# A change to a kernel

A Trainium2 kernel in Tile for eight cores. Each change is traced through the code before it is run; then its result is given, and at the end why.

## The inputs

From the reference program:

~~~python
D_MODEL = 1024
BATCH = 1
SEQ = 1024
DEPTH = 2
N_META = 16
CHUNK = 64
N_PAD = (-N_META) % CHUNK
DN_HEADS = 4
DN_HEAD_DIM = 128
DN_WIDTH = DN_HEADS * DN_HEAD_DIM
SC_GROUPS = 4
SC_WIDTH = D_MODEL - DN_WIDTH
MIX_WIDTH = DN_WIDTH + SC_WIDTH
DN_CONV = 3
SC_CONV = 3
D_FF = ((-(-8 * D_MODEL // 3) + 255) // 256) * 256
RMS_EPS = 1e-6
L2_EPS = 1e-6
IN_SIZES = (3 * DN_WIDTH, DN_WIDTH, 2 * DN_HEADS, 2 * DN_HEADS, SC_WIDTH, SC_WIDTH, SC_WIDTH)
IN_WIDTH = 4 * DN_WIDTH + 4 * DN_HEADS + 3 * SC_WIDTH
kernel_name = "hymba_gdn_shortconv_encoder"
_drawn_inputs = setup_float32
def setup_float32(seed: int = 0) -> dict:
    key = jax.random.key(0)
    ks = jax.random.split(key, 16)
    f32 = jnp.float32
    x = jax.random.normal(ks[0], (BATCH, SEQ, D_MODEL), f32)
    meta_tokens = jax.random.normal(ks[1], (N_META, D_MODEL), f32)
    norm1_w = 1.0 + 0.01 * jax.random.normal(ks[2], (DEPTH, D_MODEL), f32)
    w_in = jax.random.normal(ks[3], (DEPTH, D_MODEL, IN_WIDTH), f32) * D_MODEL ** -0.5
    conv_qkv_w = jax.random.normal(ks[4], (DEPTH, DN_CONV, 3 * DN_WIDTH), f32) * DN_CONV ** -0.5
    a_log = jnp.log(jax.random.uniform(ks[5], (DEPTH, 2, DN_HEADS), f32, minval=1.0, maxval=16.0))
    dt = jnp.exp(jax.random.uniform(ks[6], (DEPTH, 2, DN_HEADS), f32,
                                    minval=math.log(1e-3), maxval=math.log(1e-1)))
    dt_bias = dt + jnp.log(-jnp.expm1(-dt))
    dn_norm_w = 1.0 + 0.01 * jax.random.normal(ks[7], (DEPTH, DN_HEAD_DIM), f32)
    sc_conv_w = jax.random.normal(ks[8], (DEPTH, SC_CONV, SC_WIDTH), f32) * SC_CONV ** -0.5
    w_out = jax.random.normal(ks[9], (DEPTH, MIX_WIDTH, D_MODEL), f32) * MIX_WIDTH ** -0.5
    norm2_w = 1.0 + 0.01 * jax.random.normal(ks[10], (DEPTH, D_MODEL), f32)
    w_gate_up = jax.random.normal(ks[11], (DEPTH, D_MODEL, 2 * D_FF), f32) * D_MODEL ** -0.5
    w_down = jax.random.normal(ks[12], (DEPTH, D_FF, D_MODEL), f32) * D_FF ** -0.5
    final_norm_w = 1.0 + 0.01 * jax.random.normal(ks[13], (D_MODEL,), f32)
    return {"x": x, "meta_tokens": meta_tokens, "norm1_w": norm1_w, "w_in": w_in,
            "conv_qkv_w": conv_qkv_w, "a_log": a_log, "dt_bias": dt_bias,
            "dn_norm_w": dn_norm_w, "sc_conv_w": sc_conv_w, "w_out": w_out,
            "norm2_w": norm2_w, "w_gate_up": w_gate_up, "w_down": w_down,
            "final_norm_w": final_norm_w}
def setup_float32(seed=0):
    import zlib
    import numpy as np
    out = dict(_drawn_inputs(seed))
    spreads = {}
    factors = {'meta_tokens': 2.865,
     'norm1_w': 3.116,
     'dn_norm_w': 8.0,
     'norm2_w': 6.153,
     'final_norm_w': 5.486}
    for name, (base, spread) in spreads.items():
        noise = np.random.default_rng([zlib.crc32(name.encode()), seed]).standard_normal(out[name].shape)
        drawn = base * np.exp(spread * noise) if base else spread * noise
        out[name] = __import__('jax').numpy.asarray(drawn.astype(out[name].dtype))
    for name, factor in factors.items():
        out[name] = (out[name] * factor).astype(out[name].dtype)
    return out
def setup_inputs():
    return {k: jnp.asarray(v).astype(jnp.bfloat16) for k, v in setup_float32(0).items()}
~~~

## The kernel

This version passes the check below.

~~~python
import contextlib
import ml_dtypes
import numpy as np
import concourse.bass as bass
from concourse import mybir
ACT = mybir.ActivationFunctionType
ALU = mybir.AluOpType
BF = mybir.dt.bfloat16
F32 = mybir.dt.float32
ALLC = ("core_a", "core_b", "hbm")
GROUPS = [list(range(8))]
NT = 130
NO = 132
NB = 10
DQ = 4
DFF = 2816
EPS = 1e-6
def input_shard_spec():
    return {"x": (None, ALLC, None), "meta_tokens": (ALLC, None)}
def _tables():
    P, F = np.meshgrid(np.arange(128), np.arange(128), indexing="ij")
    core = np.zeros((8, 128, 268), np.float32)
    for r in range(8):
        isb = r >= 4
        core[r, :, 0:128] = (P >= F) if isb else (P <= F)
        core[r, :, 128:256] = (F <= P) if isb else (F >= P)
        core[r, :, 256] = 0.0 if isb else 1.0
        core[r, :, 257] = 1.0 if isb else 0.0
        core[r, :, 258:267] = 1
        core[r, 16:, 266] = 0
    fixed = np.zeros((128, 704), np.float32)
    fixed[:, 0:128] = P == F
    fixed[:, 128:256] = F > P
    for lv in range(7):
        b = 1 << lv
        m = -(((P // b) % 2 == 1) & (F // b == P // b - 1)).astype(np.float32) + (P == F)
        cols = [c for c in range(128) if (c // b) % 2 == 0]
        fixed[:, 256 + lv * 64:320 + lv * 64] = m[:, cols]
    return core, fixed.astype(ml_dtypes.bfloat16)
def kernel(tc, ins, outs):
    nc = tc.nc
    with contextlib.ExitStack() as es:
        _body(tc, nc, nc.vector, nc.scalar, nc.gpsimd, nc.tensor, ins, outs, es)
def _body(tc, nc, V, S, G, T, ins, outs, es):
    cp = es.enter_context(tc.sbuf_pool(name="cp", bufs=1))
    wp = es.enter_context(tc.sbuf_pool(name="wp", bufs=NB))
    sp = es.enter_context(tc.sbuf_pool(name="sp", bufs=2))
    pp = es.enter_context(tc.psum_pool(name="pp", bufs=5))
    pf = es.enter_context(tc.psum_pool(name="pf", bufs=3))
    pid = nc.partition_id()
    head = pid % 4
    isb_r = pid // 4
    core_n, fixed_n = _tables()
    def ps(shape, dt=F32):
        return pp.tile(shape, dt, name="ps", tag="ps")
    def pfl(shape, dt=F32):
        return pf.tile(shape, dt, name="pf", tag="pf")
    def ct(shape, dt, name, tag=None):
        return cp.tile(shape, dt, name=name, tag=tag or name)
    def order(later, earlier):
        tc.add_manual_dep(later.ins, earlier.ins.name,
                          mybir.DependencyInfo(mybir.DependencyClass.NoSync, mybir.DependencyReason.DATA),
                          reason="engine order")
    xt = ct([128, 1024], BF, "xt")
    ident_t = ct([128, 128], BF, "ident")
    fixed = ct([128, 576], BF, "fixed")
    core = ct([128, 268], F32, "core")
    mt = ct([2, 1024], BF, "mt")
    nrow = ct([16, 128], BF, "nrow")
    prow = ct([68, 128], BF, "prow")
    adt = ct([128, 2, 2], BF, "adt")
    ident_d = nc.inline_tensor(fixed_n[:, 0:128].copy(), name="ident_t")
    fixed_d = nc.inline_tensor(fixed_n[:, 128:].copy(), name="fixed_t")
    core_d = nc.inline_tensor(core_n, name="core_t")
    wba = [ct([128, 8, 16], BF, f"wba{l}") for l in range(2)]
    def load_wba(eng, l):
        eng.dma_start(out=wba[l][:], in_=ins["w_in"][l][:, 2048:2064].rearrange("(k p) c -> p k c", p=128))
    nc.sync.dma_start(out=ident_t[:], in_=ident_d[:, :])
    nc.sync.dma_start(out=xt[:], in_=ins["x"][0])
    nc.sync.dma_start(out=mt[:], in_=ins["meta_tokens"][:, :])
    nc.sync.dma_start(out=nrow[:], in_=ins["norm1_w"].rearrange("l (k p) -> (l k) p", p=128))
    load_wba(nc.sync, 0)
    nc.gpsimd.dma_start(out=core[:], in_=core_d[bass.ds(pid, 1)].rearrange("o p f -> p (o f)"))
    for j, nm in enumerate(("a_log", "dt_bias")):
        nc.gpsimd.dma_start(out=adt[:, j], in_=ins[nm].rearrange("l a b -> l (a b)").unsqueeze(0)[:, :, bass.ds(pid, 1)].rearrange("o l e -> o (l e)").broadcast_to([128, 2]))
    nc.gpsimd.dma_start(out=prow[50:68].unsqueeze(1), in_=ins["conv_qkv_w"].rearrange("l k (t h p) -> (l k t) h p", t=3, h=4)[:, bass.ds(head, 1)])
    nc.gpsimd.dma_start(out=prow[26:50], in_=ins["sc_conv_w"].rearrange("l k (t p) -> (l k t) p", p=128))
    nc.gpsimd.dma_start(out=prow[0:16], in_=ins["norm2_w"].rearrange("l (k p) -> (l k) p", p=128))
    nc.gpsimd.dma_start(out=prow[16:24], in_=ins["final_norm_w"].rearrange("(k p) -> k p", p=128))
    nc.gpsimd.dma_start(out=prow[24:26], in_=ins["dn_norm_w"][:, :])
    nc.scalar.dma_start(out=fixed[:], in_=fixed_d[:, :])
    load_wba(nc.gpsimd, 1)
    ident = ident_t[:]
    up = fixed[:, 0:128]
    lev = fixed[:, 128:576].rearrange("p (v c) -> p v c", v=7)
    tri = core[:, 0:128]
    minc = core[:, 128:256]
    isF = core[:, 256:257]
    isB = core[:, 257:258]
    valid = core[:, 258:267]
    wq_dma = []
    gates = []
    def wdma(out, in_):
        i = nc.sync.dma_start(out=out, in_=in_)
        if gates:
            tc.add_manual_dep(i.ins, gates.pop().ins.name,
                              mybir.DependencyInfo(mybir.DependencyClass.Sync, mybir.DependencyReason.DATA), reason="exchange first")
        if len(wq_dma) >= DQ:
            tc.add_manual_dep(i.ins, wq_dma[-DQ].ins.name,
                              mybir.DependencyInfo(mybir.DependencyClass.Sync, mybir.DependencyReason.DATA), reason="queue depth")
        wq_dma.append(i)
    def load_cols(src, c0, n):
        t = wp.tile([128, 4096], BF, name="w", tag="w")
        v = t[:, 0:8 * n].rearrange("p (k c) -> p k c", c=n)
        sv = src[:, c0:c0 + n].rearrange("(k p) c -> p k c", p=128)
        for q in range(4):
            wdma(v[:, q * 2:q * 2 + 2], sv[:, q * 2:q * 2 + 2])
        return v
    def load_rows(src, r0, nk):
        t = wp.tile([128, 4096], BF, name="w", tag="w")
        v = t[:, 0:nk * 1024].rearrange("p (k c) -> p k c", c=1024)
        sv = src[r0:r0 + nk * 128, :].rearrange("(k p) c -> p k c", p=128)
        for q in range(nk):
            wdma(v[:, q], sv[:, q])
        return v
    ones_c = ct([128, 128], BF, "ones_c")
    V.memset(ones_c[:], 1.0)
    ones_m = ct([128, 1], BF, "ones_m")
    V.memset(ones_m[:], 1.0 / 1024)
    ones_v = ct([128, 1], BF, "ones_v")
    V.memset(ones_v[:], 1.0 / 128)
    ones_f = ct([128, 128], F32, "ones_f")
    V.memset(ones_f[:], 1.0)
    zeros = ct([128, 128], BF, "zeros")
    V.memset(zeros[:], 0.0)
    nx = ct([128, 2], F32, "nx")
    V.memset(nx[:], 1.0)
    ox = ct([128, 8], F32, "ox")
    V.memset(ox[:], 1.0)
    p1 = ct([128, 7, 9, 128], BF, "p1")
    qkvc = ct([128, 3, 9, 128], BF, "qkvc")
    rg = ct([128, 9, 2], F32, "rg")
    rgx = rg[:, 0:8]
    ob = ct([128, 8, NO], BF, "ob")
    mbk = ct([128, 18], BF, "mbk")
    mb = ct([128, 2, 18], BF, "mb")
    first = ct([128, 4, 17], BF, "first")
    last = ct([128, 4, 17], BF, "last")
    for t in (mbk, mb, first, last):
        V.memset(t[:], 0.0)
    G.memset(rg[:, 8], 0.0)
    G.memset(qkvc[:, :, 8], 0.0)
    G.memset(ob[:], 0.0)
    identf = ct([128, 128], F32, "identf")
    V.tensor_copy(identf[:], ident)
    identh = ct([128, 128], F32, "identh")
    V.tensor_scalar(identh[:], ident, 1.0 / 16, None, ALU.mult)
    h = ct([128, 8, NT], F32, "h")
    hw = ct([128, 8, NT], BF, "hw")
    xn = ct([128, 8, NT], BF, "xn")
    sq = ct([128, 8, NT], BF, "sq")
    pn = ct([128, 16], F32, "pn")
    pc = ct([128, 68], F32, "pc")
    n1w = [pn[:, l * 8:l * 8 + 8] for l in range(2)]
    n2w = [pc[:, l * 8:8 + l * 8] for l in range(2)]
    fnw = pc[:, 16:24]
    dnw = [pc[:, 24 + l:25 + l] for l in range(2)]
    scw = [pc[:, 26 + l * 12:38 + l * 12] for l in range(2)]
    cw = [pc[:, 50 + l * 9:59 + l * 9] for l in range(2)]
    def prep(m0, n, w, N, eng=V):
        S.activation(sq[:, m0:m0 + n, 0:N], h[:, m0:m0 + n, 0:N], ACT.Square)
        i = eng.tensor_tensor(hw[:, m0:m0 + n, 0:N], h[:, m0:m0 + n, 0:N], w[:, m0:m0 + n].unsqueeze(2).broadcast_to([128, n, N]), ALU.mult)
        return i
    eA = ct([128, 2], F32, "eA")
    i_eA = S.activation(eA[:], adt[:, 0], ACT.Exp)
    dtb = ct([128, 2], F32, "dtb")
    V.tensor_copy(dtb[:], adt[:, 1])
    negA = ct([128, 2, 9], F32, "negA")
    for l in range(2):
        V.tensor_scalar(negA[:, l], valid, eA[:, l:l + 1], -1.0, ALU.mult, ALU.mult)
    p = ps([128, 16])
    T.matmul(p[:], lhsT=nrow[:], rhs=ident[0:16, 0:16], start=True, stop=True)
    V.tensor_copy(pn[:], p[:])
    p = ps([128, 8, 2])
    for k in range(8):
        T.matmul(p[:, k], lhsT=mt[:, k * 128:(k + 1) * 128], rhs=ident[0:2, 0:2], start=True, stop=True)
    V.tensor_copy(h[:, :, 128:130], p[:])
    def warm(n, after=None):
        p = pfl([128, 4, 128])
        for _ in range(n):
            i = T.matmul(p[:], lhsT=zeros[:], rhs=zeros[:].unsqueeze(1).broadcast_to([128, 4, 128]), start=True, stop=True)
            if after is not None:
                order(i, after)
    warm(4)
    for k4 in range(2):
        p = ps([128, 4, 128])
        for k in range(4):
            T.matmul(p[:, k], lhsT=xt[:, (k4 * 4 + k) * 128:(k4 * 4 + k + 1) * 128], rhs=ident, start=True, stop=True)
        V.tensor_copy(h[:, k4 * 4:k4 * 4 + 4, 0:128], p[:])
        i_hw = prep(k4 * 4, 4, n1w[0], NT)
    def seed(x, shape, name):
        yi = sp.tile(shape, mybir.dt.int32, name=name + "i", tag=name + "i")
        V.tensor_scalar(yi[:], x.bitcast(mybir.dt.int32), -0.5, float(0x5F3759DF), ALU.mult, ALU.add)
        return yi[:].bitcast(F32)
    def rsqrt_small(x, shape, name):
        y = seed(x, shape, name)
        for it in range(2):
            t = sp.tile(shape, F32, name=name + "t", tag=name + "t")
            V.scalar_tensor_tensor(t[:], y, -0.5, y, ALU.mult, ALU.mult)
            V.tensor_tensor(t[:], t[:], x, ALU.mult)
            yn = sp.tile(shape, F32, name=name + "y", tag=name + "y")
            V.scalar_tensor_tensor(yn[:], t[:], 1.5, y, ALU.add, ALU.mult)
            y = yn[:]
        return y
    def rsqrt_cols(cols, name):
        ys = [seed(x, [x.shape[0], 1], f"{name}{j}") for j, x in enumerate(cols)]
        for c in (3.0, 12.0):
            ts = []
            for j, x in enumerate(cols):
                t = sp.tile([x.shape[0], 1], F32, name=f"{name}t{j}", tag=f"{name}t{j}")
                V.tensor_scalar(t[:], ys[j], x, ys[j], ALU.mult, ALU.mult)
                ts.append(t)
            for j, x in enumerate(cols):
                yn = sp.tile([x.shape[0], 1], F32, name=f"{name}y{j}", tag=f"{name}y{j}")
                V.scalar_tensor_tensor(yn[:], ts[j][:], -c, ys[j], ALU.add, ALU.mult)
                ys[j] = yn[:]
        return ys
    def stats(N):
        p = ps([128, 2])
        for k in range(8):
            T.matmul(p[:, 0:1], lhsT=sq[:, k, 0:128], rhs=ones_m[:], start=(k == 0), stop=(k == 7))
        if N == NT:
            for k in range(8):
                T.matmul(p[0:2, 1:2], lhsT=sq[:, k, 128:130], rhs=ones_m[:], start=(k == 0), stop=(k == 7))
        V.tensor_scalar(nx[:, 0:1], p[:, 0:1], EPS, None, ALU.add)
        cols = [nx[:, 0:1]]
        if N == NT:
            V.tensor_scalar(nx[0:2, 1:2], p[0:2, 1:2], EPS, None, ALU.add)
            cols.append(nx[0:2, 1:2])
        return rsqrt_cols(cols, "n")
    def replicate(ys, N):
        p = ps([128, NT])
        T.matmul(p[:, 0:128], lhsT=ys[0].broadcast_to([128, 128]), rhs=identh[:], start=True, stop=True)
        if N == NT:
            T.matmul(p[:, 128:130], lhsT=ys[1].broadcast_to([2, 128]), rhs=identh[0:2, 0:2], start=True, stop=True)
        r = sp.tile([128, NT], F32, name="rep", tag="rep")
        V.tensor_copy(r[:, 0:N], p[:, 0:N])
        return r
    def make_xn(rep, N):
        V.tensor_tensor(xn[:, :, 0:N], hw[:, :, 0:N], rep[:, 0:N].unsqueeze(1).broadcast_to([128, 8, N]), ALU.mult)
    last_silu = None
    i_exp = []
    pool_last = []
    def silu(out, in_):
        nonlocal last_silu
        i = S.activation(out, in_, ACT.Silu)
        for e in i_exp:
            order(i, e)
        last_silu = i
        return i
    def layer(l):
        nonlocal last_silu, i_exp
        N2 = NT if l == 0 else 128
        w_in = ins["w_in"][l]
        wq = [None] * 3
        for t in (1, 0, 2):
            wq[t] = load_cols(w_in, t * 512, 512)
        wsc = [None] * 3
        for i in (1, 2):
            wsc[i] = load_cols(w_in, 2064 + i * 512, 512)
        def sm(shape, name, dt=F32, tag=None):
            return sp.tile(shape, dt, name=name, tag=tag or name, bufs=1)
        if l == 0:
            p = ps([128, 68])
            T.matmul(p[:], lhsT=prow[:], rhs=ident[0:68, 0:68], start=True, stop=True)
            V.tensor_copy(pc[:], p[:])
        dg = sm([128, 9, 128], "dg", BF)
        i_dg = G.tensor_tensor(dg[:], ident.unsqueeze(1).broadcast_to([128, 9, 128]), cw[l].unsqueeze(2).broadcast_to([128, 9, 128]), ALU.mult)
        dsp = sm([128, 1], "dsp")
        i_sp = S.activation(dsp[:], ones_f[:, 0:1], ACT.Softplus)
        order(i_sp, i_eA if last_silu is None else last_silu)
        rbk = sm([128, 8, NT], "rbk", BF, "osum")
        rb = sm([128, 8, 2, NT], "rb", BF)
        block1 = contextlib.ExitStack()
        cc = block1.enter_context(tc.collective(replica_groups=GROUPS, shared_outs=[rg[:], rbk[:], rb[:]], sems=3))
        y = stats(NT)
        p = ps([128, 2, 16])
        for k in range(8):
            T.matmul(p[:, 0], lhsT=hw[:, k, 0:128], rhs=wba[l][:, k], start=(k == 0), stop=(k == 7))
        for k in range(8):
            T.matmul(p[0:2, 1], lhsT=hw[:, k, 128:130], rhs=wba[l][:, k], start=(k == 0), stop=(k == 7))
        gsx = sp.tile([128, 8, 2], F32, name="gsx", tag="gsx")
        V.tensor_scalar(gsx[:], p[:, 0].rearrange("p (t j) -> p j t", t=2), y[0], 1.0 / 16, ALU.mult, ALU.mult)
        gsm = sp.tile([2, 8, 2], F32, name="gsm", tag="gsm")
        V.tensor_scalar(gsm[:], p[0:2, 1].rearrange("p (t j) -> p j t", t=2), y[1], 1.0 / 16, ALU.mult, ALU.mult)
        inc = cc.remote_dma_broadcast_einops(rgx, gsx[:], remote_sem=cc.sems[0], rearrange="R p S f -> S p R f")
        inc += cc.remote_dma_broadcast_einops(rg[0:16, 8], gsm[:], remote_sem=cc.sems[0], rearrange="R p S f -> S (R p) f")
        cc.wait_inc(cc.sems[0], inc, acquire=[rg[:]])
        xk = sm([128, 8, NT], "xk", BF)
        xqv = sm([128, 8, 2, NT], "xs", BF)
        rep = None
        for h0 in (0, 2):
            p = ps([128, 2, NT])
            for i in range(2):
                for k in range(8):
                    T.matmul(p[:, i], lhsT=wq[1][:, k, (h0 + i) * 128:(h0 + i + 1) * 128], rhs=hw[:, k, :], start=(k == 0), stop=(k == 7))
            if h0 == 0:
                rep = replicate(y, NT)
            V.tensor_tensor(xk[:, h0:h0 + 2], p[:], rep[:].unsqueeze(1).broadcast_to([128, 2, NT]), ALU.mult)
            S.activation(xk[:, h0 + 4:h0 + 6], xk[:, h0:h0 + 2], ACT.Copy)
        inc = cc.remote_dma_broadcast_einops(rbk[:], xk[:], remote_sem=cc.sems[1], rearrange="R p S f -> S p R f")
        cc.wait_inc(cc.sems[1], inc, acquire=[rbk[:]])
        evac, acopy = [], []
        for hd in range(4):
            p = ps([128, 2, NT])
            for i, t in enumerate((0, 2)):
                for k in range(8):
                    T.matmul(p[:, i], lhsT=wq[t][:, k, hd * 128:(hd + 1) * 128], rhs=hw[:, k, :], start=(k == 0), stop=(k == 7))
            evac.append(V.tensor_tensor(xqv[:, hd], p[:], rep[:].unsqueeze(1).broadcast_to([128, 2, NT]), ALU.mult))
            acopy.append(S.activation(xqv[:, hd + 4], xqv[:, hd], ACT.Copy))
        inc = cc.remote_dma_broadcast_einops(
            rb[:].rearrange("p r t f -> p r (t f)"), xqv[:].rearrange("p r t f -> p r (t f)"),
            remote_sem=cc.sems[2], rearrange="R p S f -> S p R f")
        cc.wait_inc(cc.sems[2], inc, acquire=[rb[:]])
        block1.close()
        make_xn(rep, NT)
        spl = sm([128, 9], "spl")
        S.activation(spl[:], rg[:, :, 1], ACT.Softplus, bias=dtb[:, l:l + 1])
        eb = sm([128, 9], "eb")
        i_eb = S.activation(eb[:], rg[:, :, 0], ACT.Exp, scale=-1.0)
        for e in acopy:
            order(e, i_eb)
        g = sm([128, 9], "g")
        i_g = V.tensor_tensor(g[:], spl[:], negA[:, l], ALU.mult)
        for e in evac:
            order(e, i_g)
        beta = sm([128, 9], "beta")
        V.tensor_scalar(eb[:], eb[:], 1.0, None, ALU.add)
        V.reciprocal(beta[:], eb[:])
        pg = ps([128, 2, 9])
        T.matmul(pg[:, 0], lhsT=tri, rhs=g[:], start=True, stop=True)
        T.matmul(pg[:, 1], lhsT=ones_f[:], rhs=g[:], start=True, stop=True)
        Gc = sm([128, 2, 9], "Gc")
        V.tensor_copy(Gc[:], pg[:])
        eG = sm([128, 2, 9], "eG")
        S.activation(eG[:], Gc[:], ACT.Exp)
        gl = eG[:, 1]
        ekd = sm([128, 9], "ekd")
        V.tensor_tensor(ekd[:], Gc[:, 1], Gc[:, 0], ALU.subtract)
        S.activation(ekd[:], ekd[:], ACT.Exp)
        D = sm([128, 9, 128], "D", BF)
        eGr = sm([128, 9, 128], "eGr", BF)
        Dm = sm([128, 9, 128], "Dm", BF)
        Du = sm([128, 9, 128], "Du", BF)
        XQ = sm([128, 2, 9, 128], "XQ", BF)
        i_exp = []
        for c0, n in ((0, 4), (4, 4), (8, 1)):
            p = ps([128, n, 128])
            for i in range(n):
                c = c0 + i
                i_dec = T.matmul(p[:, i], lhsT=g[:, c:c + 1].broadcast_to([128, 128]), rhs=tri, start=True, stop=True)
            df = sp.tile([128, 4, 128], F32, name="df", tag="df")
            V.tensor_tensor(df[:, 0:n], p[:], Gc[:, 0, c0:c0 + n].unsqueeze(2).broadcast_to([128, n, 128]), ALU.subtract)
            V.scalar_tensor_tensor(df[:, 0:n], df[:, 0:n], -1.0, df[:, 0:n], ALU.mult, ALU.min)
            i_exp.append(S.activation(D[:, c0:c0 + n], df[:, 0:n], ACT.Exp))
            i_exp.append(S.activation(eGr[:, c0:c0 + n], p[:], ACT.Exp))
            V.tensor_tensor(Du[:, c0:c0 + n], D[:, c0:c0 + n], up.unsqueeze(1).broadcast_to([128, n, 128]), ALU.mult)
        G.tensor_tensor(Dm[:], D[:], minc.unsqueeze(1).broadcast_to([128, 9, 128]), ALU.mult)
        i_xq = G.tensor_tensor(XQ[:, 0], ident.unsqueeze(1).broadcast_to([128, 9, 128]), gl.unsqueeze(2).broadcast_to([128, 9, 128]), ALU.mult)
        dmy = sm([128, 1], "dmy")
        silu(dmy[:], ones_f[:, 0:1])
        edge = sp.tile([128, 16], BF, name="edge", tag="edge")
        eall = sp.tile([128, 8, 16], BF, name="eall", tag="eall")
        pcs = sm([128, 4, 134], "pcs", BF)
        cs = sm([128, 4, NT], "cs", BF)
        bs = sm([128, 4, NT], "bs", BF)
        zs = sm([128, 4, NT], "zs", BF)
        mix = sm([128, 8, NT], "mix", BF)
        MG = ((0, 3), (3, 3), (6, 2))
        def proj1(p, i, w, o):
            for k in range(8):
                mm = T.matmul(p[:, i], lhsT=w[:, k, o * 128:(o + 1) * 128], rhs=xn[:, k, :], start=(k == 0), stop=(k == 7))
                if k == 0:
                    order(mm, i_dec)
        def out_proj(w, ks, m0, n, pool):
            p = pool([128, n, NT])
            for i in range(n):
                for k in ks:
                    T.matmul(p[:, i, 0:N2], lhsT=w[:, k % 4, (m0 + i) * 128:(m0 + i + 1) * 128], rhs=mix[:, k, 0:N2], start=(k == ks[0]), stop=(k == ks[-1]))
            V.tensor_tensor(h[:, m0:m0 + n, 0:N2], h[:, m0:m0 + n, 0:N2], p[:, :, 0:N2], ALU.add)
        for i0 in (0, 2):
            p = pfl([128, 2, NT])
            for i in range(2):
                proj1(p, i, wsc[1], i0 + i)
            order(S.activation(cs[:, i0:i0 + 2], p[:], ACT.Copy), i_eb)
            p = pfl([128, 2, NT])
            for i in range(2):
                proj1(p, i, wsc[2], i0 + i)
            i_p = V.tensor_tensor(pcs[:, i0:i0 + 2, 5:133], cs[:, i0:i0 + 2, 0:128], p[:, :, 0:128], ALU.mult)
            V.tensor_tensor(pcs[:, i0:i0 + 2, 1:3], cs[:, i0:i0 + 2, 128:130], p[:, :, 128:130], ALU.mult)
        ev = edge[:].rearrange("p (t e) -> p t e", e=4)
        V.tensor_copy(ev[:, :, 0:2], pcs[:, :, 1:9].rearrange("p t (a b) -> p t a b", b=4)[:, :, :, 0])
        V.tensor_copy(ev[:, :, 2:3], pcs[:, :, 2:3])
        V.tensor_copy(ev[:, :, 3:4], pcs[:, :, 132:133])
        oall = sm([128, 8, NO], "oall", BF)
        block2 = contextlib.ExitStack()
        cc2 = block2.enter_context(tc.collective(replica_groups=GROUPS, shared_outs=[eall[:], oall[:]], sems=2))
        inc = cc2.remote_dma_broadcast_einops(eall[:], edge[:], remote_sem=cc2.sems[0], repeat="R p f -> S p R f")
        cc2.wait_inc(cc2.sems[0], inc, acquire=[eall[:]])
        def halo():
            er = eall[:].rearrange("p r (t k a) -> p k t a r", t=4, k=2)
            V.tensor_copy(first[:, :, 0:16].rearrange("p t (a r) -> p t a r", a=2), er[:, 0])
            V.tensor_copy(last[:, :, 1:17].rearrange("p t (a r) -> p t a r", a=2), er[:, 1])
            lv_ = last[:, :, 0:16].rearrange("p t (a r) -> p t a r", a=2)
            rv_ = first[:, :, 1:17].rearrange("p t (a r) -> p t a r", a=2)
            V.tensor_copy(pcs[:, :, 0:8].rearrange("p t (a b) -> p t a b", b=4)[:, :, :, 0:1], lv_[:, :, :, bass.ds(pid, 1)])
            for a, col in ((0, 3), (1, 133)):
                V.tensor_copy(pcs[:, :, col:col + 1], rv_[:, :, a, bass.ds(pid, 1)])
        fill = []
        box = {}
        def f_b(i0, i):
            if i == 0:
                box["p"] = pfl([128, 2, NT])
            proj1(box["p"], i, wsc[0], i0 + i)
            if i == 1:
                S.activation(bs[:, i0:i0 + 2], box["p"][:], ACT.Copy)
        def f_z(i0, i):
            if i == 0:
                box["p"] = pfl([128, 2, NT])
            proj1(box["p"], i, wz, i0 + i)
            if i == 1:
                silu(zs[:, i0:i0 + 2], box["p"][:])
                if i0 == 2:
                    V.tensor_scalar(zs[:], zs[:], dnw[l], None, ALU.mult)
        def f_sc(i0):
            p = pfl([128, 2, 132])
            for i in range(2):
                for kk in range(3):
                    T.matmul(p[:, i], lhsT=dgs[:, kk * 4 + i0 + i], rhs=pcs[:, i0 + i, kk:kk + 132], start=(kk == 0), stop=(kk == 2))
            V.tensor_tensor(mix[:, 4 + i0:6 + i0, 0:128], p[:, :, 4:132], bs[:, i0:i0 + 2, 0:128], ALU.mult)
            V.tensor_tensor(mix[:, 4 + i0:6 + i0, 128:130], p[:, :, 0:2], bs[:, i0:i0 + 2, 128:130], ALU.mult)
        for i0 in (0, 2):
            for i in range(2):
                fill.append(lambda i0=i0, i=i: f_b(i0, i))
        fill.append(halo)
        for i0 in (0, 2):
            fill.append(lambda i0=i0: f_sc(i0))
        def filler(cnt=1):
            for _ in range(cnt):
                if fill:
                    fill.pop(0)()
        V.tensor_copy(mbk[:, 1:17].rearrange("p (r two) -> p r two", two=2), rbk[:, :, 128:130])
        gates.append(V.tensor_copy(mbk[:, 17:18], rbk[:, 0, 0:1]))
        def recv_qv():
            for t in range(2):
                V.tensor_copy(mb[:, t, 1:17].rearrange("p (r two) -> p r two", two=2), rb[:, :, t, 128:130])
            V.tensor_copy(mb[:, :, 17:18], rb[:, 0, :, 0:1])
        def conv_meta_k():
            p = ps([128, 16])
            for kk in (1, 0, 2):
                T.matmul(p[:], lhsT=dg[:, kk * 3 + 1], rhs=mbk[:, kk:kk + 16], start=(kk == 1), stop=(kk == 2))
            silu(qkvc[:, 1, 8, 0:16], p[:])
        def conv_meta_qv():
            p = ps([128, 2, 16])
            for i, t in enumerate((0, 2)):
                for kk in (1, 0, 2):
                    T.matmul(p[:, i], lhsT=dg[:, kk * 3 + t], rhs=mb[:, i, kk:kk + 16], start=(kk == 1), stop=(kk == 2))
            for i, t in enumerate((0, 2)):
                silu(qkvc[:, t, 8, 0:16], p[:, i])
        def conv(c0, t):
            src = rbk[:] if t == 1 else rb[:, :, t // 2]
            p = pfl([128, 4, 128])
            T.matmul(p[:], lhsT=dg[:, 3 + t], rhs=src[:, c0:c0 + 4, 0:128], start=True, stop=False)
            T.matmul(p[:, :, 1:128], lhsT=dg[:, t], rhs=src[:, c0:c0 + 4, 0:127], start=False, stop=False)
            if c0 == 0:
                T.matmul(p[:, 0, 0:1], lhsT=dg[:, t], rhs=src[:, 7, 129:130], start=False, stop=False)
                T.matmul(p[:, 1:4, 0:1], lhsT=dg[:, t], rhs=src[:, 0:3, 127:128], start=False, stop=False)
            else:
                T.matmul(p[:, :, 0:1], lhsT=dg[:, t], rhs=src[:, c0 - 1:c0 + 3, 127:128], start=False, stop=False)
            n = 4 if c0 == 0 else 3
            T.matmul(p[:, 0:n, 127:128], lhsT=dg[:, 6 + t], rhs=src[:, c0 + 1:c0 + 1 + n, 0:1], start=False, stop=False)
            T.matmul(p[:, :, 0:127], lhsT=dg[:, 6 + t], rhs=src[:, c0:c0 + 4, 1:128], start=False, stop=True)
            silu(qkvc[:, t, c0:c0 + 4], p[:])
        if l == 0:
            G.tensor_copy(p1[:, 0:4].rearrange("p a b f -> p (a b) f"), ident.unsqueeze(1).broadcast_to([128, 36, 128]))
            order(V.tensor_copy(p1[:, 4:7].rearrange("p a b f -> p (a b) f"), ident.unsqueeze(1).broadcast_to([128, 27, 128])), i_g)
        dgs = sm([128, 12, 128], "dgs", BF)
        i_dgs = G.tensor_tensor(dgs[:], ident.unsqueeze(1).broadcast_to([128, 12, 128]), scw[l].unsqueeze(2).broadcast_to([128, 12, 128]), ALU.mult)
        if pool_last:
            order(i_dgs, pool_last[0])
            order(i_dg, pool_last[0])
        sqk = sm([128, 2, 9, 128], "sqk", BF)
        ssx = sm([128, 2, 9], "ssx")
        br = sm([128, 9], "br")
        inV = sm([128, 9], "inV")
        inK = sm([128, 9], "inK")
        cU = sm([128, 9], "cU")
        osc = sm([128, 9, 2], "osc")
        t9 = sm([128, 9], "t9")
        def ssk(c0, n):
            r = slice(c0, c0 + n)
            V.tensor_tensor(sqk[:, 1, r], qkvc[:, 1, r], qkvc[:, 1, r], ALU.mult)
            p = ps([128, n])
            for i in range(n):
                T.matmul(p[:, i:i + 1], lhsT=sqk[:, 1, c0 + i], rhs=ones_c[:, 0:1], start=True, stop=True)
            V.tensor_scalar(ssx[:, 1, r], p[:], EPS, None, ALU.add)
            V.reciprocal(cU[:, r], ssx[:, 1, r])
            V.tensor_tensor(cU[:, r], cU[:, r], beta[:, r], ALU.mult)
        def kscal1():
            V.tensor_scalar(inK[:], cU[:], isB, isF, ALU.mult, ALU.add)
            V.tensor_tensor(inK[:], inK[:], eG[:, 0], ALU.mult)
            V.tensor_scalar(osc[:, :, 0], cU[:], isF, isB, ALU.mult, ALU.add)
            V.tensor_scalar(osc[:, :, 1], osc[:, :, 0], -1.0, None, ALU.mult)
        def kscal2():
            rk = rsqrt_small(ssx[:, 1], [128, 9], "k9")
            V.tensor_tensor(br[:], beta[:], rk, ALU.mult)
            V.tensor_tensor(t9[:], ssx[:, 1], rk, ALU.mult)
            V.tensor_scalar(t9[:], t9[:], isF, None, ALU.mult)
            V.scalar_tensor_tensor(inV[:], br[:], isB, t9[:], ALU.mult, ALU.add)
        U = sm([128, 9, 128], "U", BF)
        DA = sm([128, 2, 9, 128], "DA", BF)
        VK = sm([128, 2, 9, 128], "VK", BF)
        def gram_k(c0, n):
            p = ps([128, n, 128])
            for i in range(n):
                T.matmul(p[:, i], lhsT=qkvc[:, 1, c0 + i], rhs=qkvc[:, 1, c0 + i], start=True, stop=True)
            for i in range(n):
                c = c0 + i
                V.scalar_tensor_tensor(U[:, c], p[:, i], cU[:, c:c + 1], Du[:, c], ALU.mult, ALU.mult)
        ktok = sm([128, 9, 128], "ktok", BF)
        vtok = sm([128, 9, 128], "vtok", BF)
        def bc(x, c0, n):
            return x[:, c0:c0 + n].unsqueeze(2).broadcast_to([128, n, 128])
        def tok(t, dst, c0, n):
            p = pfl([128, n, 128])
            for i in range(n):
                T.matmul(p[:, i], lhsT=qkvc[:, t, c0 + i], rhs=ident, start=True, stop=True)
            S.activation(dst[:, c0:c0 + n], p[:], ACT.Copy)
        def tok_k(c0, n):
            tok(1, ktok, c0, n)
            r = slice(c0, c0 + n)
            G.tensor_tensor(DA[:, 0, r], ktok[:, r], bc(ekd, c0, n), ALU.mult)
            G.tensor_tensor(VK[:, 1, r], ktok[:, r], bc(inK, c0, n), ALU.mult)
        def tok_v(c0, n):
            tok(2, vtok, c0, n)
            r = slice(c0, c0 + n)
            G.tensor_tensor(VK[:, 0, r], vtok[:, r], bc(inV, c0, n), ALU.mult)
        def q_side(c0, n):
            r = slice(c0, c0 + n)
            G.tensor_tensor(XQ[:, 1, r], qkvc[:, 0, r], eGr[:, r], ALU.mult)
            V.tensor_tensor(sqk[:, 0, r], qkvc[:, 0, r], qkvc[:, 0, r], ALU.mult)
        def ssq():
            p = pfl([128, 2, 8])
            for c in range(8):
                T.matmul(p[:, 0, c:c + 1], lhsT=sqk[:, 0, c], rhs=ones_c[:, 0:1], start=True, stop=True)
            if l == 0:
                for r in range(8):
                    T.matmul(p[0:2, 1, r:r + 1], lhsT=sqk[:, 0, 8, 2 * r:2 * r + 2], rhs=ones_c[:, 0:1], start=True, stop=True)
            V.tensor_scalar(ob[:, :, 130], p[:, 0], EPS, 128.0 * EPS, ALU.add, ALU.mult)
            if l == 0:
                V.tensor_scalar(ob[0:2, :, 131], p[0:2, 1], EPS, 128.0 * EPS, ALU.add, ALU.mult)
        def gram_q(c0, n):
            p = pfl([128, n, 128])
            for i in range(n):
                T.matmul(p[:, i], lhsT=qkvc[:, 1, c0 + i], rhs=qkvc[:, 0, c0 + i], start=True, stop=True)
            V.tensor_tensor(DA[:, 1, c0:c0 + n], p[:], Dm[:, c0:c0 + n], ALU.mult)
        TC = sm([128, 2, 9, 128], "TC", BF)
        def inv_init(c0, n):
            i_tc = G.tensor_copy(TC[:].rearrange("p t n f -> p (t n) f"), ident.unsqueeze(1).broadcast_to([128, 2 * n, 128]))
            order(i_xq, i_tc)
            if pool_last:
                order(i_tc, pool_last[0])
        def blk(ap, b, odd):
            return ap.rearrange("p (n two b) -> p n two b", two=2, b=b)[:, :, odd]
        def blkn(ap, b, odd):
            return ap.rearrange("p n (m two b) -> p n m two b", two=2, b=b)[:, :, :, odd]
        def inv_a(c0, n, lv):
            b = 1 << lv
            p = ps([128, n, 64])
            pv = p[:].rearrange("p n (m b) -> p n m b", b=b)
            T.matmul(pv, lhsT=ident, rhs=blk(ident, b, 0).unsqueeze(1).broadcast_to([128, n, 64 // b, b]), start=True, stop=False)
            for i in range(n):
                T.matmul(p[:, i], lhsT=U[:, c0 + i], rhs=blk(TC[:, 1, c0 + i], b, 0), start=False, stop=(i == n - 1))
            V.tensor_tensor(blkn(p1[:, lv, c0:c0 + n], b, 0), pv,
                            lev[:, lv].rearrange("p (m b) -> p m b", b=b).unsqueeze(1).broadcast_to([128, n, 64 // b, b]), ALU.mult)
        def inv_b(c0, n, lv, dve):
            b = 1 << lv
            cs_ = slice(c0, c0 + n)
            P = p1[:, lv]
            pa = ps([128, n, 64])
            pb = ps([128, n, 64])
            for i in range(n):
                T.matmul(pa[:, i], lhsT=TC[:, 0, c0 + i], rhs=blk(P[:, c0 + i], b, 0), start=True, stop=True)
            for i in range(n):
                T.matmul(pb[:, i], lhsT=P[:, c0 + i], rhs=blk(TC[:, 0, c0 + i], b, 1), start=True, stop=True)
            S.activation(blkn(TC[:, 1, cs_], b, 0), pa[:].rearrange("p n (m b) -> p n m b", b=b), ACT.Copy)
            V.tensor_copy(blkn(TC[:, 0, cs_], b, 1), pb[:].rearrange("p n (m b) -> p n m b", b=b))
        inv_init(0, 9)
        conv(0, 1)
        conv(4, 1)
        conv_meta_k()
        ssk(0, 4)
        gram_k(0, 4)
        ssk(4, 5)
        gram_k(4, 4)
        gram_k(8, 1)
        kscal1()
        recv_qv()
        wsc[0] = load_cols(w_in, 2064, 512)
        wz = load_cols(w_in, 1536, 512)
        wo = [load_rows(ins["w_out"][l], i * 512, 4) for i in (1, 0)][::-1]
        extra = {0: [lambda: tok_k(0, 4), lambda: conv(0, 0)],
                 1: [lambda: (tok_k(4, 4), tok_k(8, 1)), lambda: conv(4, 0), conv_meta_qv],
                 2: [lambda: conv(0, 2), lambda: q_side(0, 4)],
                 3: [lambda: conv(4, 2), lambda: q_side(4, 5), kscal2],
                 4: [lambda: gram_q(0, 4), lambda: tok_v(0, 4)],
                 5: [lambda: gram_q(4, 4), lambda: tok_v(4, 4), lambda: tok_v(8, 1)],
                 6: [lambda: gram_q(8, 1), ssq]}
        for lv in range(7):
            m = 5 if lv < 4 else 4
            inv_a(0, 4, lv)
            filler()
            inv_a(4, m, lv)
            inv_b(0, 4, lv, False)
            ex = extra[lv]
            ex[0]()
            inv_b(4, m, lv, True)
            for f in ex[1:]:
                f()
            filler()
        filler(100)
        UW = sm([128, 2, 9, 128], "UW", BF, "rb")
        Bm = sm([128, 9, 128], "Bm", F32, "sqk")
        def fin1(c0, n, dve):
            p = ps([128, n, 2, 128])
            for i in range(n):
                T.matmul(p[:, i], lhsT=TC[:, bass.ds(isb_r, 1), c0 + i].rearrange("p o f -> p (o f)"), rhs=VK[:, :, c0 + i], start=True, stop=True)
            if dve:
                V.tensor_tensor(UW[:, :, c0:c0 + n].rearrange("p t n f -> p n t f"), p[:], osc[:, c0:c0 + n].unsqueeze(3).broadcast_to([128, n, 2, 128]), ALU.mult)
            else:
                for i in range(n):
                    for j in (1, 0):
                        S.activation(UW[:, j, c0 + i], p[:, i, j], ACT.Copy, scale=osc[:, c0 + i, j:j + 1])
        f2 = []
        def fin2(c0, n):
            pa = ps([128, n, 128])
            pb = ps([128, n, 128])
            for i in range(n):
                T.matmul(pa[:, i], lhsT=UW[:, 1, c0 + i], rhs=DA[:, 0, c0 + i], start=True, stop=True)
            for i in range(n):
                f2.append(T.matmul(pb[:, i], lhsT=DA[:, 0, c0 + i], rhs=UW[:, 0, c0 + i], start=True, stop=True))
            V.tensor_tensor(XQ[:, 0, c0:c0 + n], XQ[:, 0, c0:c0 + n], pa[:], ALU.add)
            S.activation(Bm[:, c0:c0 + n], pb[:], ACT.Copy)
        def fin3(c0, n):
            p = pfl([128, n, 128])
            for i in range(n):
                order(T.matmul(p[:, i], lhsT=ident, rhs=XQ[:, 1, c0 + i], start=True, stop=False), f2[-1])
                T.matmul(p[:, i], lhsT=UW[:, 1, c0 + i], rhs=DA[:, 1, c0 + i], start=False, stop=True)
            S.activation(XQ[:, 1, c0:c0 + n], p[:], ACT.Copy)
        fin1(8, 1, False)
        fin1(0, 2, True)
        fin1(6, 2, False)
        fin2(8, 1)
        fin1(2, 2, True)
        fin2(0, 2)
        fin1(4, 2, True)
        fin2(6, 2)
        fin2(2, 2)
        fin2(4, 2)
        fin3(0, 4)
        fin3(4, 4)
        if l == 0:
            fin3(8, 1)
        def dyn(ap, idx):
            return ap[:, bass.ds(idx, 1)]
        Sa = sm([128, 9, 128], "Sa", BF, "Du")
        V.tensor_scalar(Sa[:, 0], Bm[:, 8], isF, None, ALU.mult)
        def o_u(n):
            ph = n + isb_r * (7 - 2 * n)
            po = pfl([128, 128])
            T.matmul(po[:], lhsT=dyn(UW[:, 0], ph).rearrange("p o f -> p (o f)"), rhs=dyn(DA[:, 1], ph).rearrange("p o f -> p (o f)"), start=True, stop=False)
            return po
        def o_out(n):
            ph = n + isb_r * (7 - 2 * n)
            po = o_u(n)
            T.matmul(po[:], lhsT=Sa[:, n], rhs=dyn(XQ[:, 1], ph).rearrange("p o f -> p (o f)"), start=False, stop=True)
            S.activation(dyn(ob, ph)[:, :, 0:128], po[:].unsqueeze(1), ACT.Copy)
        obox = {}
        def of(m, half):
            if half == 0:
                obox["p"] = ps([128, NT])
            p = obox["p"]
            for k in (4, 5) if half == 0 else (6, 7):
                T.matmul(p[:, 0:N2], lhsT=wo[1][:, k % 4, m * 128:(m + 1) * 128], rhs=mix[:, k, 0:N2], start=(k == 4), stop=(k == 7))
            if half == 1:
                V.tensor_tensor(h[:, m, 0:N2], h[:, m, 0:N2], p[:, 0:N2], ALU.add)
        for n in range(8):
            ph = n + isb_r * (7 - 2 * n)
            p = ps([128, 128])
            i_c = T.matmul(p[:], lhsT=dyn(XQ[:, 0], ph).rearrange("p o f -> p (o f)"), rhs=Sa[:, n], start=True, stop=True)
            V.tensor_tensor(Sa[:, n + 1], p[:], dyn(Bm, ph).rearrange("p o f -> p (o f)"), ALU.add)
            of(n, 0)
            of(n, 1)
            if n >= 1:
                o_out(n - 1)
        o_out(7)
        if l == 0:
            p = ps([128, 16])
            T.matmul(p[:], lhsT=UW[:, 0, 8], rhs=DA[:, 1, 8, 0:16], start=True, stop=True)
            om = sm([128, 16], "om")
            V.tensor_copy(om[:], p[:])
            p = ps([128, 16])
            T.matmul(p[:], lhsT=Sa[:, 8], rhs=XQ[:, 1, 8, 0:16], start=True, stop=True)
            V.scalar_tensor_tensor(ob[:, :, 128:130], p[:].rearrange("p (r two) -> p r two", two=2), isB,
                                   om[:].rearrange("p (r two) -> p r two", two=2), ALU.mult, ALU.add)
        inc = cc2.remote_dma_broadcast_einops(oall[:], ob[:], remote_sem=cc2.sems[1], rearrange="R p S f -> S p R f")
        cc2.wait_inc(cc2.sems[1], inc, acquire=[oall[:]])
        block2.close()
        for i0 in (0, 2):
            for i in range(2):
                f_z(i0, i)
        warm(8)
        osum = sm([128, 4, NT], "osum")
        osq = sm([128, 4, NT], "osq", BF)
        p = ps([128, 8])
        for i0 in (0, 2):
            r = slice(i0, i0 + 2)
            i_os = V.tensor_tensor(osum[:, r, 0:N2], oall[:, r, 0:N2], oall[:, 4 + i0:6 + i0, 0:N2], ALU.add)
            S.activation(osq[:, r, 0:N2], osum[:, r, 0:N2], ACT.Square)
            for hd in (i0, i0 + 1):
                i_ss = T.matmul(p[:, hd:hd + 1], lhsT=osq[:, hd, 0:128], rhs=ones_v[:], start=True, stop=True)
                if l == 0:
                    T.matmul(p[0:2, 4 + hd:5 + hd], lhsT=osq[:, hd, 128:130], rhs=ones_v[:], start=True, stop=True)
        V.tensor_tensor(ox[:, 0:4], p[:, 0:4], oall[:, 0:4, 130], ALU.add)
        if l == 0:
            V.tensor_tensor(ox[0:2, 4:8], p[0:2, 4:8], oall[0:2, 0:4, 131], ALU.add)
        warm(4, i_ss)
        yo = rsqrt_small(ox[:], [128, 8], "o")
        yob = sm([128, 8], "yob", BF)
        V.tensor_copy(yob[:], yo)
        for i0 in (0, 2):
            r = slice(i0, i0 + 2)
            V.tensor_tensor(osum[:, r, 0:N2], osum[:, r, 0:N2], zs[:, r, 0:N2], ALU.mult)
        for i0 in (0, 2):
            p = ps([128, 2, NT])
            for i in range(2):
                hd = i0 + i
                T.matmul(p[:, i, 0:128], lhsT=yob[:, hd:hd + 1].broadcast_to([128, 128]), rhs=ident, start=True, stop=True)
                if l == 0:
                    T.matmul(p[:, i, 128:130], lhsT=yob[0:2, 4 + hd:5 + hd].broadcast_to([2, 128]), rhs=ident[0:2, 0:2], start=True, stop=True)
            V.tensor_tensor(mix[:, i0:i0 + 2, 0:N2], osum[:, i0:i0 + 2, 0:N2], p[:, :, 0:N2], ALU.mult)
        pool_last.clear()
        for m0 in (0, 2, 4, 6):
            out_proj(wo[0], (0, 1, 2, 3), m0, 2, ps)
            i = prep(m0, 2, n2w[l], N2, G if m0 in (0, 4) else V)
            if m0 == 4:
                pool_last.append(i)
        wgu = ins["w_gate_up"][l]
        act = sp.tile([128, 22, NT], BF, name="act", tag="xs", bufs=1)
        blk_g = blk_u = None
        for i0 in range(0, 22, 2):
            if i0 % 4 == 0:
                n = min(512, DFF - i0 * 128)
                blk_g = load_cols(wgu, i0 * 128, n)
                blk_u = load_cols(wgu, DFF + i0 * 128, n)
            if i0 == 0:
                y = stats(N2)
            if i0 == 4:
                make_xn(rep, N2)
            src = hw if i0 < 4 else xn
            pg_ = ps([128, 2, NT])
            pu_ = ps([128, 2, NT])
            for w, p in ((blk_g, pg_), (blk_u, pu_)):
                for i in range(2):
                    o = (i0 % 4 + i) * 128
                    for k in range(8):
                        T.matmul(p[:, i, 0:N2], lhsT=w[:, k, o:o + 128], rhs=src[:, k, 0:N2], start=(k == 0), stop=(k == 7))
            sg = sp.tile([128, 2, NT], BF, name="sg", tag="sg")
            if i0 == 0:
                rep = replicate(y, N2)
            if i0 < 4:
                rb2 = rep[:, 0:N2].unsqueeze(1).broadcast_to([128, 2, N2])
                gt = sp.tile([128, 2, NT], F32, name="gt", tag="gt")
                V.tensor_tensor(gt[:, :, 0:N2], pg_[:, :, 0:N2], rb2, ALU.mult)
                silu(sg[:, :, 0:N2], gt[:, :, 0:N2])
                ut = sp.tile([128, 2, NT], F32, name="ut", tag="ut")
                V.tensor_tensor(ut[:, :, 0:N2], pu_[:, :, 0:N2], rb2, ALU.mult)
                V.tensor_tensor(act[:, i0:i0 + 2, 0:N2], sg[:, :, 0:N2], ut[:, :, 0:N2], ALU.mult)
            else:
                silu(sg[:, :, 0:N2], pg_[:, :, 0:N2])
                V.tensor_tensor(act[:, i0:i0 + 2, 0:N2], sg[:, :, 0:N2], pu_[:, :, 0:N2], ALU.mult)
        wd = [load_rows(ins["w_down"][l], i * 512, 4 if i < 5 else 2) for i in range(6)]
        nw = n1w[1] if l == 0 else fnw
        for m0, n in MG:
            p = ps([128, n, NT])
            for i in range(n):
                for k in range(22):
                    T.matmul(p[:, i, 0:N2], lhsT=wd[k // 4][:, k % 4, (m0 + i) * 128:(m0 + i + 1) * 128], rhs=act[:, k, 0:N2], start=(k == 0), stop=(k == 21))
            V.tensor_tensor(h[:, m0:m0 + n, 0:N2], h[:, m0:m0 + n, 0:N2], p[:, :, 0:N2], ALU.add)
            prep(m0, n, nw, N2)
    layer(0)
    layer(1)
    y = stats(128)
    ot = ct([128, 1024], BF, "ot", "xt")
    for k4 in range(2):
        p = ps([128, 4, 128])
        for k in range(4):
            T.matmul(p[:, k], lhsT=hw[:, k4 * 4 + k, 0:128], rhs=ident, start=True, stop=True)
        V.tensor_scalar(ot[:, k4 * 512:(k4 + 1) * 512], p[:].rearrange("p k f -> p (k f)"), y[0], 1.0 / 16, ALU.mult, ALU.mult)
    og = ct([128, 8, 1024], BF, "og", "p1")
    with tc.collective(replica_groups=GROUPS, shared_outs=[og[:]], sems=1) as cc:
        (sem,) = cc.sems
        inc = cc.remote_dma_broadcast_einops(og[:], ot[:], remote_sem=sem, repeat="R p f -> S p R f")
        cc.wait_inc(sem, inc, acquire=[og[:]])
    nc.sync.dma_start(out=outs[0][0].rearrange("(r p) f -> p r f", p=128), in_=og[:])
~~~

## The check

Each version is built for the chip and then run in the instruction-level simulator with its race detector on. The run must end, and the outputs must be finite and agree with the reference within bounds. A version can fail by a data race, a semaphore race, a deadlock, NaN or inf, wrong values, a read of memory that it has not written, or a refusal by the build. The simulator fills memory that was never written with NaN and refuses most reads of bytes that still belong to an earlier tile. Tile gives a tile its slot at its first write; tiles of one tag take their slots in the order in which the code first writes them, while other ready work may be reordered; a deadlock over slots is found when the kernel is built.

## Change 1, to the kernel above

~~~diff
--- before.py
+++ after.py
@@ -202,16 +202,22 @@
         yi = sp.tile(shape, mybir.dt.int32, name=name + "i", tag=name + "i")
         V.tensor_scalar(yi[:], x.bitcast(mybir.dt.int32), -0.5, float(0x5F3759DF), ALU.mult, ALU.add)
         return yi[:].bitcast(F32)
-    def rsqrt_small(x, shape, name):
+    def rsqrt_step(x, shape, name, out=None):
         y = seed(x, shape, name)
-        for it in range(2):
-            t = sp.tile(shape, F32, name=name + "t", tag=name + "t")
-            V.scalar_tensor_tensor(t[:], y, -0.5, y, ALU.mult, ALU.mult)
-            V.tensor_tensor(t[:], t[:], x, ALU.mult)
-            yn = sp.tile(shape, F32, name=name + "y", tag=name + "y")
-            V.scalar_tensor_tensor(yn[:], t[:], 1.5, y, ALU.add, ALU.mult)
-            y = yn[:]
-        return y
+        t = sp.tile(shape, F32, name=name + "t", tag=name + "t")
+        V.tensor_tensor(t[:], y, y, ALU.mult)
+        w = sp.tile(shape, F32, name=name + "w", tag=name + "w")
+        V.tensor_tensor(w[:], t[:], x, ALU.mult)
+        ys = sp.tile(shape, F32, name=name + "s", tag=name + "s")
+        V.tensor_scalar(ys[:], y, -5.0 / 16, None, ALU.mult)
+        q = sp.tile(shape, F32, name=name + "q", tag=name + "q")
+        V.scalar_tensor_tensor(q[:], w[:], -21.0 / 5, w[:], ALU.add, ALU.mult)
+        q2 = sp.tile(shape, F32, name=name + "r", tag=name + "r")
+        V.scalar_tensor_tensor(q2[:], q[:], 7.0, w[:], ALU.add, ALU.mult)
+        if out is None:
+            out = sp.tile(shape, F32, name=name + "y", tag=name + "y")[:]
+        V.scalar_tensor_tensor(out, q2[:], -7.0, ys[:], ALU.add, ALU.mult)
+        return out
     def rsqrt_cols(cols, name):
         ys = [seed(x, [x.shape[0], 1], f"{name}{j}") for j, x in enumerate(cols)]
         for c in (3.0, 12.0):
@@ -442,9 +448,6 @@
         for i0 in (0, 2):
             for i in range(2):
                 fill.append(lambda i0=i0, i=i: f_b(i0, i))
-        fill.append(halo)
-        for i0 in (0, 2):
-            fill.append(lambda i0=i0: f_sc(i0))
         def filler(cnt=1):
             for _ in range(cnt):
                 if fill:
@@ -499,7 +502,9 @@
         t9 = sm([128, 9], "t9")
         def ssk(c0, n):
             r = slice(c0, c0 + n)
-            V.tensor_tensor(sqk[:, 1, r], qkvc[:, 1, r], qkvc[:, 1, r], ALU.mult)
+            i_sk = V.tensor_tensor(sqk[:, 1, r], qkvc[:, 1, r], qkvc[:, 1, r], ALU.mult)
+            if box.get("U"):
+                order(i_sk, box["U"])
             p = ps([128, n])
             for i in range(n):
                 T.matmul(p[:, i:i + 1], lhsT=sqk[:, 1, c0 + i], rhs=ones_c[:, 0:1], start=True, stop=True)
@@ -512,7 +517,7 @@
             V.tensor_scalar(osc[:, :, 0], cU[:], isF, isB, ALU.mult, ALU.add)
             V.tensor_scalar(osc[:, :, 1], osc[:, :, 0], -1.0, None, ALU.mult)
         def kscal2():
-            rk = rsqrt_small(ssx[:, 1], [128, 9], "k9")
+            rk = rsqrt_step(ssx[:, 1], [128, 9], "k9")
             V.tensor_tensor(br[:], beta[:], rk, ALU.mult)
             V.tensor_tensor(t9[:], ssx[:, 1], rk, ALU.mult)
             V.tensor_scalar(t9[:], t9[:], isF, None, ALU.mult)
@@ -526,7 +531,7 @@
                 T.matmul(p[:, i], lhsT=qkvc[:, 1, c0 + i], rhs=qkvc[:, 1, c0 + i], start=True, stop=True)
             for i in range(n):
                 c = c0 + i
-                V.scalar_tensor_tensor(U[:, c], p[:, i], cU[:, c:c + 1], Du[:, c], ALU.mult, ALU.mult)
+                box["U"] = V.scalar_tensor_tensor(U[:, c], p[:, i], cU[:, c:c + 1], Du[:, c], ALU.mult, ALU.mult)
         ktok = sm([128, 9, 128], "ktok", BF)
         vtok = sm([128, 9, 128], "vtok", BF)
         def bc(x, c0, n):
@@ -539,7 +544,7 @@
         def tok_k(c0, n):
             tok(1, ktok, c0, n)
             r = slice(c0, c0 + n)
-            G.tensor_tensor(DA[:, 0, r], ktok[:, r], bc(ekd, c0, n), ALU.mult)
+            order(G.tensor_tensor(DA[:, 0, r], ktok[:, r], bc(ekd, c0, n), ALU.mult), cc2.triggers[0])
             G.tensor_tensor(VK[:, 1, r], ktok[:, r], bc(inK, c0, n), ALU.mult)
         def tok_v(c0, n):
             tok(2, vtok, c0, n)
@@ -547,7 +552,7 @@
             G.tensor_tensor(VK[:, 0, r], vtok[:, r], bc(inV, c0, n), ALU.mult)
         def q_side(c0, n):
             r = slice(c0, c0 + n)
-            G.tensor_tensor(XQ[:, 1, r], qkvc[:, 0, r], eGr[:, r], ALU.mult)
+            order(G.tensor_tensor(XQ[:, 1, r], qkvc[:, 0, r], eGr[:, r], ALU.mult), cc2.triggers[0])
             V.tensor_tensor(sqk[:, 0, r], qkvc[:, 0, r], qkvc[:, 0, r], ALU.mult)
         def ssq():
             p = pfl([128, 2, 8])
@@ -594,7 +599,11 @@
             for i in range(n):
                 T.matmul(pb[:, i], lhsT=P[:, c0 + i], rhs=blk(TC[:, 0, c0 + i], b, 1), start=True, stop=True)
             S.activation(blkn(TC[:, 1, cs_], b, 0), pa[:].rearrange("p n (m b) -> p n m b", b=b), ACT.Copy)
-            V.tensor_copy(blkn(TC[:, 0, cs_], b, 1), pb[:].rearrange("p n (m b) -> p n m b", b=b))
+            pbv = pb[:].rearrange("p n (m b) -> p n m b", b=b)
+            if dve:
+                V.tensor_copy(blkn(TC[:, 0, cs_], b, 1), pbv)
+            else:
+                S.activation(blkn(TC[:, 0, cs_], b, 1), pbv, ACT.Copy)
         inv_init(0, 9)
         conv(0, 1)
         conv(4, 1)
@@ -604,16 +613,15 @@
         ssk(4, 5)
         gram_k(4, 4)
         gram_k(8, 1)
-        kscal1()
         recv_qv()
         wsc[0] = load_cols(w_in, 2064, 512)
         wz = load_cols(w_in, 1536, 512)
         wo = [load_rows(ins["w_out"][l], i * 512, 4) for i in (1, 0)][::-1]
-        extra = {0: [lambda: tok_k(0, 4), lambda: conv(0, 0)],
+        extra = {0: [lambda: (kscal1(), tok_k(0, 4)), lambda: conv(0, 0)],
                  1: [lambda: (tok_k(4, 4), tok_k(8, 1)), lambda: conv(4, 0), conv_meta_qv],
                  2: [lambda: conv(0, 2), lambda: q_side(0, 4)],
                  3: [lambda: conv(4, 2), lambda: q_side(4, 5), kscal2],
-                 4: [lambda: gram_q(0, 4), lambda: tok_v(0, 4)],
+                 4: [lambda: gram_q(0, 4), lambda: tok_v(0, 4), halo],
                  5: [lambda: gram_q(4, 4), lambda: tok_v(4, 4), lambda: tok_v(8, 1)],
                  6: [lambda: gram_q(8, 1), ssq]}
         for lv in range(7):
@@ -621,14 +629,12 @@
             inv_a(0, 4, lv)
             filler()
             inv_a(4, m, lv)
-            inv_b(0, 4, lv, False)
+            inv_b(0, 4, lv, lv < 3)
             ex = extra[lv]
             ex[0]()
             inv_b(4, m, lv, True)
             for f in ex[1:]:
                 f()
-            filler()
-        filler(100)
         UW = sm([128, 2, 9, 128], "UW", BF, "rb")
         Bm = sm([128, 9, 128], "Bm", F32, "sqk")
         def fin1(c0, n, dve):
@@ -660,9 +666,11 @@
         fin1(8, 1, False)
         fin1(0, 2, True)
         fin1(6, 2, False)
+        f_sc(0)
         fin2(8, 1)
         fin1(2, 2, True)
         fin2(0, 2)
+        f_sc(2)
         fin1(4, 2, True)
         fin2(6, 2)
         fin2(2, 2)
@@ -735,9 +743,8 @@
         if l == 0:
             V.tensor_tensor(ox[0:2, 4:8], p[0:2, 4:8], oall[0:2, 0:4, 131], ALU.add)
         warm(4, i_ss)
-        yo = rsqrt_small(ox[:], [128, 8], "o")
         yob = sm([128, 8], "yob", BF)
-        V.tensor_copy(yob[:], yo)
+        rsqrt_step(ox[:], [128, 8], "o", yob[:])
         for i0 in (0, 2):
             r = slice(i0, i0 + 2)
             V.tensor_tensor(osum[:, r, 0:N2], osum[:, r, 0:N2], zs[:, r, 0:N2], ALU.mult)
~~~

### Trace

1. The diff in order.
   - `rsqrt_small` becomes `rsqrt_step`: one step of six V operations after the seed, new `sp` tags with suffixes w, s, q and r, optional `out`.
   - `halo` and both `f_sc` leave `fill`.
   - `ssk` gains a V order edge on `box["U"]`, set in `gram_k`.
   - `kscal2` calls the new function.
   - `tok_k` (`DA[:, 0]`) and `q_side` (`XQ[:, 1]`) gain order edges on `cc2.triggers[0]`.
   - `inv_b` now uses `dve`: the `TC[:, 0]` evacuation goes to V or S.
   - `kscal1` moves into `extra[0]`, and `halo` into `extra[4]`.
   - The first `inv_b` call gets `lv < 3`.
   - The second `filler()` and `filler(100)` go.
   - `f_sc(0)` and `f_sc(2)` move between the `fin` calls (PSUM tag `pf`).
   - `yob` is written directly by `rsqrt_step`.

2. Does one step give the right root? With w = x·y², `q = (w - 21/5)·w`, `q2 = (q + 7)·w`, and the result is `(q2 - 7)·(-5/16)·y`. Expanded, this is y·(35 - 35w + 21w² - 5w³)/16. At w = 1 it gives 16/16 = 1. This is the truncated series of w^(-1/2) around 1, with next term 35/128·(1-w)⁴. The seed is good to about 3.5%, so |1-w| is near 0.07 and the error is near 7e-6. That is far below bf16 resolution.

3. Can the intermediates overflow or be unset? For chunk 8 the padded columns of `qkvc` are zero, so `ssx` is 1e-6, y is about 1000, `t` about 1e6 and w about 1. All nine columns of `ssx[:, 1]` come from `ssk(0, 4)` and `ssk(4, 5)`. `ox` begins with `V.memset(ox[:], 1.0)`, so its unused meta rows stay positive. Every value is finite.

4. Are the tiles and operands sound? `t`, `w`, `ys`, `q` and `q2` are each written before they are read. The last operation reads two fp32 SBUF tiles and writes bf16 `yob[:]`, which is elementwise. `yob` is now created before the call, and its readers (`yob[:, hd:hd + 1]`, `yob[0:2, ...]`) come after. The suffixes on `o` give `ow`, `os`, `oq` and `or`, none of which equals an existing `sp` tag such as `osq`, `osc` or `osum`.

5. Space, with 32-byte rounding per partition: `wp` 10·8192 = 81920; `cp` 46720 (largest `p1`/`og` 16384, `qkvc` 6912, `h` 4160); single-buffer `sp` 69728; double-buffer `sp` 12288. The old total is 210656. The change adds 4·128 for `k9` and 4·64 for `o`, and drops `oy` (64): +704, giving 211360. The Trainium skill's page "SBUF — State Buffer" gives about 208 KiB usable, or 212992. About 1,500 bytes remain. PSUM stays at 5 + 3 banks.

6. Does `fill` still run fully? It holds four `f_b` entries. The loop calls `filler()` once per level: lv 0 and 1 run `f_b(0, 0)` and `f_b(0, 1)`, lv 2 and 3 run `f_b(2, 0)` and `f_b(2, 1)`, lv 4 to 6 find it empty. So `bs[:, 0:4]` is written by lv 3, ahead of either `f_sc`. Losing `filler(100)` strands nothing. `box["p"]` is not touched by the new key `"U"`.

7. Can `f_sc` read unwritten `pcs` columns? It reads `kk:kk + 132`, so columns 0 to 133. The projections write 1:3 and 5:133; `halo` writes 0 and 4 (the four-column groups of 0:8), then 3 and 133. `halo` in `extra[4]` is traced before `f_sc(0)`, which follows `fin1(6, 2, False)`. Its source `eall` has `cc2.wait_inc(cc2.sems[0], inc, acquire=[eall[:]])` above it. Covered.

8. Are `mix[:, 4:8]` ready for `of`? `f_sc(0)` writes 4 and 5, `f_sc(2)` writes 6 and 7, and `of(0, 0)` comes only in the recurrence loop after `fin3`. `out_proj` reads only 0 to 3. The `f_sc` tile is 2·132·4 = 1056 bytes, within one bank.

9. Could the `pf` slots lock? At `f_sc(0)` the earlier `pf` tiles are those of `gram_q(8, 1)` and `ssq`, each emptied by V work that does not need `f_sc`. The two `f_sc` tiles are each emptied by two V multiplies needing only `bs`. `fin3` then needs `f2[-1]`, whose inputs are UW and DA. `f_sc` waits on `halo`, hence on the edge exchange, whose inputs precede all of this on every core. No cycle.

10. Does the `ssk` edge loop back? `ssk(0, 4)` finds no `"U"` in the layer's fresh `box`. `ssk(4, 5)` is ordered after `U[:, 3]`, which needs `cU[:, 0:4]`, `Du` and four Gram matmuls. `gram_k(0, 4)` has its `ps` tile before that of `ssk(4, 5)`. Both ends are V, so program direction is kept.

11. Could the trigger edges hold Pool forever? The first exchange is traced long before `tok_k`, and its `edge` needs `cs`, `pcs` and `xn`, none of which read `DA` or `XQ[:, 1]`. Pool's earlier `i_tc` and `i_xq` do not wait on `DA` either. The definition of `triggers` is not printed; an entry for the first broadcast being indexable is the natural reading, since `cc2` has issued one by then. The edges only delay work; data ordering stays with the tracked accesses.

12. Does moving `kscal1` leave `inK` late? `(kscal1(), tok_k(0, 4))` evaluates left to right, so `inK` is written before Pool reads it. It needs all of `cU`, done in `ssk(4, 5)`. Outside `kscal1`, `osc` is first read in `fin1`.

13. Is the S evacuation legal? At lv 3, 4, 5 and 6 S copies fp32 PSUM `pbv` to strided bf16 SBUF, odd blocks of `TC[:, 0]`, after the matmuls that read `TC[:, 0]`. At lv 0 to 2, and for the second half, V does it. The slices written equal the old ones. The Trainium skill's ScalarE page puts copy in every table set.

14. `UW` takes the `rb` slot and `Bm` the `sqk` slot. The last `rb` readers are `conv(4, 2)` at lv 3 and `conv_meta_qv` at lv 1; `sqk` ends in `ssq` at lv 6. Both precede the first writes, and the moved `f_sc` reads neither.

15. No fault follows from the printed lines. The riskiest new access is `f_sc(0)` reading the halo columns of `pcs`; it is closed by `halo` in `extra[4]` behind the `eall` acquire. The remaining doubt is the unseen `cc2.triggers` and the thin SBUF margin. The forecast is that the version passes.

Verdict before the run: it passes the check (chance of passing: 88 in 100).

### Result

The version passed the check.

## Why change 1 passed

A near version read memory that it had not written, or went out of bounds:

~~~text
concourse.bass_interp.WorkerFailure: Worker process crashed during simulation: 3 (exit code 1), 5 (exit code 1), 6 (exit code 1), 7 (exit code 1), 8 (exit code 1)
Worker 3 raised RuntimeError: Attempt to read data for sbuf tensor inK_604 (id: 95) accessed memory that's uninitialized
(The other workers' errors are in this exception's `raised`, and on stderr.)
~~~

From that version to this one:

~~~diff
--- before.py
+++ after.py
@@ -618,5 +618,5 @@
         wz = load_cols(w_in, 1536, 512)
         wo = [load_rows(ins["w_out"][l], i * 512, 4) for i in (1, 0)][::-1]
-        extra = {0: [lambda: tok_k(0, 4), lambda: conv(0, 0), kscal1],
+        extra = {0: [lambda: (kscal1(), tok_k(0, 4)), lambda: conv(0, 0)],
                  1: [lambda: (tok_k(4, 4), tok_k(8, 1)), lambda: conv(4, 0), conv_meta_qv],
                  2: [lambda: conv(0, 2), lambda: q_side(0, 4)],
~~~

The place most easily broken is the moved `kscal1()`. It alone writes `inK`, and `tok_k(0, 4)` has Pool read it through `bc(inK, c0, n)` into `VK[:, 1, r]`. In the old kernel `kscal1()` stood before the level loop. Now `lambda: (kscal1(), tok_k(0, 4))` calls it first, so Tile traces the V write before the Pool read and orders the two engines; all nine columns of `cU` were traced earlier in `ssk(0, 4)` and `ssk(4, 5)`.

The near version's only differing line is `extra[0]`: `[lambda: tok_k(0, 4), lambda: conv(0, 0), kscal1]`. There the read was traced with no earlier writer, so no dependency could make Pool wait, and worker 3 reported `inK_604` as "uninitialized"; the errors of the other four workers that crashed are not printed. The deciding rule, dependencies follow the order in which the code issues accesses, comes from the code and the tool's tracking, and the message agrees.

The other moves keep writers first too: `halo` in `extra[4]` precedes `f_sc(0)`, the four `f_b` entries finish at level 3, and `mix[:, 4:8]` is filled before `of(0, 0)`.

On a chip. No chip run of this version is shown, and a pass in the simulator leaves that open.

The trace in hindsight. The forecast was right. Step 12 decided it: the tuple evaluates left to right, so `inK` is written first. Step 14 is wrong in one detail: `conv_meta_qv` reads `mb`, which `recv_qv` copied out of `rb` before the level loop, so it is not a reader of `rb`; the last reader is `conv(4, 2)` at level 3, and the step's conclusion stands. Step 15 named the halo columns as the riskiest access, while the near run shows `inK` was the fragile one. Step 9 lists two earlier `pf` tiles where the pool has three slots; the third, `tok_v(8, 1)`, is emptied by S and does not wait on `f_sc` either. Step 11 rested on the unprinted `cc2.triggers`; the pass settles that it can be indexed and closes no cycle. The step 5 total recounts to 211360 bytes, and the build accepted it.

To carry over. When a change moves a tile's only writer into a list of deferred calls, run the list in order and check that the writer is called before the first call that reads the tile, on whichever engine.
